# A change to a kernel

A Trainium2 kernel in raw Bass. Each change is traced through the code before it is run; then its result is given, and at the end why.

## The inputs

From the reference program:

~~~python
D_MODEL = 1024
BATCH = 1
SEQ = 1024
DEPTH = 2
GRID_W = 64
Q_BLOCK = 128
HEAD_DIM = 64
EPS = 1e-6
ROPE_THETA = 10000.0
A_HEADS = 8
A_KV_HEADS = 2
A_GROUPS = A_HEADS // A_KV_HEADS
A_Q = A_HEADS * HEAD_DIM
A_KV = A_KV_HEADS * HEAD_DIM
A_OUT = A_Q
B_HEADS = 8
B_NOPE = 64
B_ROPE = 32
B_V = 64
B_Q_LORA = 256
B_KV_LORA = 128
B_OUT = B_HEADS * B_V
C_HEADS = 16
C_KV_HEADS = 4
C_GROUPS = C_HEADS // C_KV_HEADS
C_Q = C_HEADS * HEAD_DIM
C_KV = C_KV_HEADS * HEAD_DIM
WINDOW = 128
EVEN_IN = A_Q + 2 * A_KV + A_OUT + B_Q_LORA + B_KV_LORA + B_ROPE + B_OUT
EVEN_MIX = A_OUT + B_OUT
ODD_IN = C_Q + 2 * C_KV + C_Q
ODD_MIX = C_Q
N_EVEN = (DEPTH + 1) // 2
N_ODD = DEPTH // 2
DEPTH_2 = 1
CHUNK = 64
D_MIX = D_MODEL
D_LRU = D_MIX // 2
LRU_BLOCKS = 8
LRU_BLOCK = D_LRU // LRU_BLOCKS
CONV_WIDTH = 4
LRU_C = 8.0
GLA_HEADS = 4
GLA_DV = (D_MIX - D_LRU) // GLA_HEADS
GLA_DK = GLA_DV // 2
GLA_K = GLA_HEADS * GLA_DK
GLA_V = GLA_HEADS * GLA_DV
GATE_RANK = 16
GATE_TAU = 16.0
def setup_inputs(seed=0):
    out = dict(first_inputs(seed))
    for name, value in second_inputs(seed + 1).items():
        if name != "x":
            out[name + "_2"] = value
    return out
def setup_inputs(seed=0):
    import zlib
    import numpy as np
    out = dict(_drawn_inputs(seed))
    spreads = {}
    factors = {'norm_w': 8.0,
     'a_q_norm': 8.0,
     'a_k_norm': 8.0,
     'b_q_lora_norm': 8.0,
     'b_kv_lora_norm': 8.0,
     'c_sink': 8.0,
     'norm1_2': 2.899,
     'lru_ba_2': 36.326,
     'lru_bi_2': 32.542,
     'gla_b_alpha_2': 8.0,
     'gla_norm_2': 6.818,
     'norm2_2': 4.29,
     'final_norm_2': 7.767,
     'conv_b_2': 3.217}
    for name, (base, spread) in spreads.items():
        noise = np.random.default_rng([zlib.crc32(name.encode()), seed]).standard_normal(out[name].shape)
        drawn = base * np.exp(spread * noise) if base else spread * noise
        out[name] = __import__('jax').numpy.asarray(drawn.astype(out[name].dtype))
    for name, factor in factors.items():
        out[name] = (out[name] * factor).astype(out[name].dtype)
    return out
~~~

## The kernel

This version passes the check below. Parts that the changes do not touch are left out, as marked.

~~~python
from contextlib import ExitStack
import numpy as np
import concourse.bass as bass
from concourse import mybir
F32 = mybir.dt.float32
F32R = mybir.dt.float32r
ALU = mybir.AluOpType
ACT = mybir.ActivationFunctionType
AX_X = mybir.AxisListType.X
P = 128
SEQ = 1024
DM = 1024
TT = SEQ // P
DT = DM // P
HALF = 512
# ... lines 16 to 47 left out
    at = angles(tok, B_ROPE)
# ... lines 49 to 56 left out
    at, where = 0, {}
# ... lines 58 to 61 left out
class Signal:
    def __init__(self, sem, known):
        self.sem, self.known, self.n, self.values = sem, known, 0, {}
    def up(self, *key, by=1):
        self.n += by
        self.values[key] = self.n
        return self.sem, by
    def landed(self, *key):
        return self.up(*key, by=16)
    def at(self, *key):
        return self.sem, (1 if self.known is None else self.known[key])
# ... lines 73 to 79 left out
    def up(self, *key):
        return self.chain.up(self.name, *key)
    def at(self, *key):
        return self.chain.at(self.name, *key)
def rows(i, n=P):
    return slice(i * n, (i + 1) * n)
def halves(h):
    return slice(h * HALF, (h + 1) * HALF)
def build(nc, d, where, known):
    pe, act, dve, pool, sp = nc.tensor, nc.scalar, nc.vector, nc.gpsimd, nc.sync
# ... lines 90 to 95 left out
    def place(name, kb, shape, dt=F32):
        return nc.alloc_sbuf_tensor_at(name, shape, dt, offset=BASE + int(kb * 1024))
# ... lines 98 to 100 left out
    ps = ctx.enter_context(nc.psum_tensor("ps", [P, 8, HALF], F32))
    def pair(b, r=slice(0, P)):
        return ps[r, b:b + 2, :].rearrange("p b n -> p (b n)")
    MOD = place("MOD", 0, [P, 48])
# ... lines 105 to 123 left out
    X = place("X", 3, [P, DT, SEQ])
    SQX = place("SQX", 35, [P, 3, SEQ])
    MIX = place("MIX", 79.5, [P, DT, SEQ])
# ... lines 127 to 130 left out
    HH = place("HH", 143.5, [P, DT, SEQ], F32R)
    HL = place("HL", 175.5, [P, DT, SEQ], F32R)
# ... lines 133 to 135 left out
    FIRST = Stage(X, SQX, HH, HL)
# ... lines 137 to 142 left out
    def tile(*args, **more):
        tiles.append(Tile(*args, **more))
        return len(tiles) - 1
    def cols(w, c0, m=P):
        v = w.rearrange("(k p) n -> p k n", p=P)
        return lambda dst: [(dst, v[:, :, c0:c0 + m])]
# ... lines 149 to 156 left out
    w_high, w_low, w_used = signal("w_high"), signal("w_low"), signal("w_used")
    ev_act, ev_dve = signal("ev_act"), signal("ev_dve")
    def evicted(t):
        return (ev_act if tiles[t].gone == "act" else ev_dve).at(t)
    def sp_weights(t):
        if t >= 2:
            sp.wait_ge(*w_low.at(t - 2))
        raw, _, _ = places(t)
        for dst, src in tiles[t].pieces(raw):
            sp.dma_start(dst, src).then_inc(*w_loaded[t % 2].landed(t))
    def act_high(t):
        raw, high, _ = places(t)
        user = t - 2
        while user >= 0 and tiles[user].own:
            user -= 2
        act.wait_ge(*w_loaded[t % 2].at(t))
        if user >= 0:
            act.wait_ge(*w_used.at(user))
        act.activation(high[:, :, :], raw[:, :, :], ACT.Copy).then_inc(*w_high.up(t))
    def pool_low(t):
        raw, high, low = places(t)
        pool.wait_ge(*w_high.at(t))
        pool.tensor_tensor(low[:, :, :], raw[:, :, :], high[:, :, :].bitcast(F32), ALU.subtract).then_inc(*w_low.up(t))
    def pe_feature(t, k, high, low):
        s, w = t % 2, tiles[t]
        _, wh, wl = places(t)
        if k == 0:
            pe.wait_ge(*w_low.at(t))
# ... lines 185 to 187 left out
        terms = ((both, high), (both, low)) if w.stacked else ((wh, high), (wh, low), (wl, high))
        for n, (wt, x) in enumerate(terms):
            for h in range(2):
                last = pe.matmul(ps[0:w.out, 2 * s + h, :], wt[:, k, :], x[:, k, halves(h)],
                                 start=(k == 0 and n == 0), stop=(k == w.kt - 1 and n == len(terms) - 1))
        if k == w.kt - 1:
            last.then_inc(*w_used.up(t))
        return last
    def pe_tile(t, high, low, made=None, beside=None):
        for k in range(tiles[t].kt):
            if made:
                pe.wait_ge(*made(k))
            pe_feature(t, k, high, low)
            if beside:
                beside(k)
    def pe_tile_freeing(t, high, low, freed):
        for k in range(tiles[t].kt):
            last = pe_feature(t, k, high, low)
            if k < tiles[t].kt - 1:
                last.then_inc(*freed.up(k))
    def pe_two_tiles(first, second, high, low, made):
        for k in range(DT - 2):
            pe.wait_ge(*made(k))
            pe_feature(first, k, high, low)
            pe_feature(second, k, high, low)
        for t in (first, second):
            for k in range(DT - 2, DT):
                pe.wait_ge(*made(k))
                pe_feature(t, k, high, low)
    def act_evict(t, dst, func=ACT.Copy, scale=1.0):
        act.wait_ge(*w_used.at(t))
        act.activation(dst, pair(2 * (t % 2), slice(0, tiles[t].out)), func, scale=scale).then_inc(*ev_act.up(t))
    even_in, odd_in, second_in = d["even_w_in"][0], d["odd_w_in"][0], d["w_in_2"][0]
    EVEN_LAT = [tile(cols(even_in, E_CQ + i * P)) for i in range(3)]
    EVEN_V = tile(cols(even_in, E_V))
    EVEN_KR = tile(cols(even_in, E_KR, B_ROPE), m=B_ROPE, gone="dve", stacked=True)
    QK_ORDER = (4, 0, 1, 2, 3)
    EVEN_QK = [tile(cols(even_in, E_Q + i * P)) for i in QK_ORDER]
    EVEN_GATES = [tile(cols(even_in, c0 + i * P)) for i in range(4) for c0 in (E_GA, E_GB)]
    EVEN_PROJ = EVEN_LAT + [EVEN_V, EVEN_KR] + EVEN_QK + EVEN_GATES
    uq = d["b_w_uq"][0].rearrange("(k p) (h e) -> p k h e", p=P, e=B_NOPE + B_ROPE)
    def nope(i):
        def pieces(dst):
            v = dst.rearrange("p k (h e) -> p k h e", h=2)
            return [(v[:, k, :, :], uq[:, k, 2 * i:2 * i + 2, 0:B_NOPE]) for k in range(2)]
        return pieces
    def ropes(i):
        def pieces(dst):
            v = dst.rearrange("p k (h e) -> p k h e", h=4)
            return [(v[:, k, :, :], uq[:, k, 4 * i:4 * i + 4, B_NOPE:]) for k in range(2)]
        return pieces
    B_PARTS = [("n", 0), ("k", 0), ("r", 0), ("r", 1), ("n", 1), ("k", 1), ("n", 2), ("k", 2), ("n", 3), ("k", 3)]
    uk = d["b_w_uk"][0].rearrange("c h e -> c (h e)")
# ... lines 241 to 247 stand in the diff
    S_LRU = [tile(cols(second_in, S_LX + i * P), gone="dve", own=None if i else LRU_FIRST) for i in range(4)]
    S_Z16 = tile(cols(second_in, S_Z, 16), m=16, gone="dve", stacked=True)
    S_KEY = [tile(cols(second_in, S_K + i * P), gone="dve") for i in range(2)]
    S_VAL = [tile(cols(second_in, S_V + i * P), gone="dve") for i in range(4)]
    S_QRY = [tile(cols(second_in, S_Q + i * P), gone="dve") for i in range(2)]
    S_GATES = [tile(cols(second_in, c0 + i * P), gone="dve") for c0 in (S_LG, S_G) for i in range(4)]
    S_OUT = [tile(cols(d["w_out_2"][0], i * P), gone="dve") for i in range(8)]
    def act_two_tiles(first):
        act_high(first)
        act_high(first + 1)
    sq_made, sq_summed = signal("sq_made"), signal("sq_summed")
    tok_summed, ms_made, sr_made, rc_made = signal("tok_summed"), signal("ms_made"), signal("sr_made"), signal("rc_made")
    spread_made, spread_turned = signal("spread_made"), signal("spread_turned")
    def act_square(n, f, buffer=None, gain=1.0, made=sq_made, summed=sq_summed, at=FIRST):
        buffer = buffer or at.sq
        if f >= 2:
            act.wait_ge(*summed.at(n, f - 2))
        act.activation(buffer[:, f % 2, :], at.x[:, f, :], ACT.Square, scale=gain).then_inc(*made.up(n, f))
    def act_last_square(n, h, buffer=None, gain=1.0, made=sq_made, summed=sq_summed, at=FIRST):
        buffer, f = buffer or at.sq, DT - 1
        act.wait_ge(*summed.at(n, f - 2))
        act.activation(buffer[:, f % 2, halves(h)], at.x[:, f, halves(h)], ACT.Square, scale=gain).then_inc(*made.up(n, f, h))
    def dve_add_last_square(n, h, buffer=SQX, made=sq_made, summed=sq_summed):
        f = DT - 1
        dve.wait_ge(*made.at(n, f, h))
        dve.wait_ge(*summed.at(n, f - 1))
        dve.tensor_tensor(buffer[:, 2, halves(h)], buffer[:, 2, halves(h)], buffer[:, f % 2, halves(h)], ALU.add).then_inc(
            *summed.up(n, f, h))
    def dve_no_squares(n, buffer=SQX, summed=sq_summed):
        dve.memset(buffer[:, 2, :], 0.0).then_inc(*summed.up(n, -1))
    def dve_add_square(n, f, buffer=SQX, made=sq_made, summed=sq_summed):
        dve.wait_ge(*made.at(n, f))
        dve.wait_ge(*summed.at(n, f - 1))
        dve.tensor_tensor(buffer[:, 2, :], buffer[:, 2, :], buffer[:, f % 2, :], ALU.add).then_inc(*summed.up(n, f))
    def pe_stay_awake(n, bank):
        for _ in range(n):
            pe.matmul(ps[:, bank, 0:P], IDENT[:, :], IDENT[:, :], start=True, stop=True)
    def pe_token_sums(n, bank, buffer=SQX, summed=sq_summed, by_halves=True):
        if not by_halves:
            pe.wait_ge(*summed.at(n, DT - 1))
        for t in range(TT):
            if by_halves and t % 4 == 0:
                pe.wait_ge(*summed.at(n, DT - 1, t // 4))
            last = pe.matmul(ps[:, bank, t:t + 1], buffer[:, 2, rows(t)], ONEC[:, 0:1], start=True, stop=True)
# ... lines 292 to 299 left out
    def dve_spread(n, rc, at=FIRST, spot=None):
        spot = at.sq[:, 0, :] if spot is None else spot
        dve.wait_ge(*rc_made.at(n))
        for h in range(2):
            dve.tensor_copy(spot[:, halves(h)].rearrange("p (t n) -> p t n", t=4),
                            rc[:, 4 * h:4 * h + 4].unsqueeze(2).to_broadcast([P, 4, P])).then_inc(*spread_made.up(n, h))
    def pe_spread(n, at=FIRST, spot=None, bank=6):
# ... lines 307 to 313 left out
    def dve_normalize(n, gain, shift, turned=None, at=FIRST, plain=None):
        dve.wait_ge(*spread_turned.at(turned or n))
        for f in range(DT + 1):
# ... lines 317 to 323 left out
            if f:
                p = f - 1
                dve.wait_ge(*n_high.at(n, p))
                dve.scalar_tensor_tensor(at.low[:, p, :], T1[:, p % 2, :], shift[:, p:p + 1] if shift is not None else 0.0,
                                         at.high[:, p, :].bitcast(F32), ALU.add, ALU.subtract).then_inc(*n_low.up(n, p))
# ... lines 329 to 337 left out
    m_high, m_low = signal("m_high"), signal("m_low")
    def act_split_mix(n, mix):
        for f in range(DT):
            act.activation(HH[:, f, :], mix(f), ACT.Copy).then_inc(*m_high.up(n, f))
    def dve_split_mix(n, mix):
        for f in range(DT):
            dve.wait_ge(*m_high.at(n, f))
            dve.tensor_tensor(HL[:, f, :], mix(f), HH[:, f, :].bitcast(F32), ALU.subtract).then_inc(*m_low.up(n, f))
    def dve_last_residual(t, gate=None, at=FIRST):
        f = DT - 1
        dve.wait_ge(*w_used.at(t))
        for h in range(2):
            dve.scalar_tensor_tensor(at.x[:, f, halves(h)], ps[:, 2 * (t % 2) + h, :], gate[:, f:f + 1] if gate is not None else 1.0,
                                     at.x[:, f, halves(h)], ALU.mult, ALU.add).then_inc(*(ev_dve.up(t) if h else ev_dve.up(t, 0)))
    def dve_residual(t, f, gate=None, at=FIRST):
        dve.wait_ge(*w_used.at(t))
        dve.scalar_tensor_tensor(at.x[:, f, :], pair(2 * (t % 2)), gate[:, f:f + 1] if gate is not None else 1.0, at.x[:, f, :],
                                 ALU.mult, ALU.add).then_inc(*ev_dve.up(t))
    def act_out_tiles(ts, n, more=None, at=FIRST):
        for f, t in enumerate(ts):
            if f + 1 < DT:
                act_high(t + 1)
            if f == DT - 1:
                break
            act.wait_ge(*ev_dve.at(t))
            act_square(n, f, at=at)
            if more:
                more(f)
        for h in range(2):
            act.wait_ge(*(ev_dve.at(t) if h else ev_dve.at(t, 0)))
            act_last_square(n, h, at=at)
            if more:
                more(DT - 1, h)
# ... lines 371 to 385 left out
        for name, src, n in of:
# ... lines 387 to 405 left out
    def sp_mod_rows(n):
# ... lines 407 to 409 left out
        sp.dma_start(MKW[:, n % 2, :], d["ada_w"][layer, rows(k), part * DM:(part + 1) * DM]).then_inc(*mk_loaded[n % 2].landed(n))
# ... lines 411 to 428 left out
    def dve_mod_part(m):
# ... lines 430 to 432 left out
        dve.tensor_tensor(MOD[:, c], ps[:, 6, 0:DT], col["ada_b"][:, c], ALU.add).then_inc(*mod_made.up("part", m))
# ... lines 434 to 441 left out
    def sp_start():
        sp.dma_start(IDENT[:, :], const("ident")).then_inc(*ident_in.landed())
# ... lines 444 to 447 left out
        for i, (dst, src) in enumerate(packs):
            sp.dma_start(dst, src).then_inc(*packs_in.landed(i))
        for k in range(DT):
            if k >= 4:
                sp.wait_ge(*awk_used.at(k - 4))
            sp.dma_start(AWK[:, k % 4, :], d["ada_w"][0, rows(k), 0:2 * DM]).then_inc(*awk_loaded[k % 4].landed(k))
# ... lines 454 to 477 left out
    def act_start():
# ... lines 479 to 487 left out
        for f in range(DT):
            act.wait_ge(*x_turned.at(f))
            act.activation(X[:, f, :], pair(2 * (f % 2)), ACT.Copy).then_inc(*x_copied.up(f))
# ... lines 491 to 503 left out
    def dve_scaled(f):
        dve.wait_ge(*x_copied.at(f))
        dve.tensor_tensor(XN[:, f, :], X[:, f, :], pair(6), ALU.mult).then_inc(*xn_made.up(f))
    def dve_start():
# ... lines 508 to 531 left out
        dve.tensor_tensor(MOD[:, 0:16], ps[:, 4, 0:16], col["ada_b"][:, 0:16], ALU.add).then_inc(*mod_made.up(0, "sum", "first"))
        dve.wait_ge(*mod_made.at(0, "sum", "first"))
        dve_mod_gain(0)
    def dve_modulate():
        for f in range(DT + 1):
# ... lines 537 to 542 left out
            if f:
                p = f - 1
                dve.wait_ge(*n_high.at(0, p))
                dve.tensor_tensor(HL[:, p, :], T1[:, p % 2, :], HH[:, p, :].bitcast(F32), ALU.subtract).then_inc(
# ... lines 547 to 571 left out
    CQH, CQL = place("CQH", 35, [P, 2, SEQ], F32R), place("CQL", 15, [P, 2, SEQ], F32R)
    CKH, CKL = place("CKH", 23, [P, 1, SEQ], F32R), place("CKL", 27, [P, 1, SEQ], F32R)
# ... lines 574 to 590 left out
    def sp_swap(r, src, dst, parts, width=16):
# ... lines 592 to 651 left out
    def dve_rope_add(r, dst, cos, sin, rows_=slice(0, P)):
# ... lines 653 to 866 left out
    QN, KN, QR = place("QN", 143.5, [P, 4, SEQ]), place("KN", 159.5, [P, 4, SEQ]), place("QR", 175.5, [P, 2, SEQ])
# ... lines 868 to 888 left out
    def act_query(D, h, piece):
# ... lines 890 to 896 left out
        else:
            src, at = QR[rows(h % 4, 32), h // 4, :], rope_parts_of(h)[piece - 3]
# ... lines 899 to 904 left out
    def rest_query(eng, D, h, piece):
# ... lines 906 to 911 left out
        elif piece == 2:
            eng.wait_ge(*k_high.at(g, h))
            eng.tensor_tensor(D.KS[h % 2][HD - base:2 * HD - base, :], KN[base:base + HD, h // 2, :],
                              D.KS[h % 2][base:base + HD, :].bitcast(F32), ALU.subtract).then_inc(*k_low.up(g, h))
        else:
            src, parts = QR[rows(h % 4, 32), h // 4, :], rope_parts_of(h)
            at = parts[piece - 1]
            eng.wait_ge(*r_high.at(g, h, 1))
            eng.tensor_tensor(D.QRS[h % 2][at:at + 32, :], src, D.QRS[h % 2][parts[0]:parts[0] + 32, :].bitcast(F32),
                              ALU.subtract).then_inc(*r_low.up(g, h, piece - 3))
    def pool_values(D, h):
# ... lines 923 to 929 left out
        pool.tensor_tensor(v[:, :, HD:P], D.values(h), v[:, :, 0:HD].bitcast(F32), ALU.subtract).then_inc(*v_low.up(g, h))
# ... lines 931 to 978 left out
    def dve_dense(D):
        g = D.tag
        for s in range(N + 6):
# ... lines 982 to 985 left out
            if 2 <= s < N + 2:
# ... lines 987 to 989 left out
                for j in range(2):
                    dve.wait_ge(*h_out.at(g, p, j))
                    at = (slice(0, P), slice(4 * j, 4 * j + 4), rows(p % 2))
                    dve.tensor_tensor(D.PTL[p // 2 % 2][at], ps[:, 4 + j, :].rearrange("p (k n) -> p k n", k=4),
                                      D.PTH[p // 2 % 2][at].bitcast(F32), ALU.subtract).then_inc(*l_out.up(g, p, j))
# ... lines 995 to 1099 left out
    def dve_a_key(g):
        dve.wait_ge(*k_high.at("A", g))
        dve.tensor_tensor(A.KS[g][rows(1 - g, HD), :], QKA[rows(g, HD), 4, :], A.KS[g][rows(g, HD), :].bitcast(F32),
                          ALU.subtract).then_inc(*first_lows[1].up("A", g))
# ... lines 1104 to 1116 left out
    def pool_attention_a():
        pool.wait_ge(*va_copied.at())
        pool.wait_ge(*w_used.at(EVEN_PROJ[-1]))
        def beside(s):
            if s in (18, 20):
# ... lines 1122 to 1124 left out
                pool.wait_ge(*w_low.at(t))
            elif s == 22:
                pool.wait_ge(*uv_high.at())
                pool_in_turn()
                pool.tensor_tensor(UVL[:, :], UV[:, :], UVH[:, :].bitcast(F32), ALU.subtract).then_inc(*uv_low.up())
# ... lines 1130 to 1134 left out
    def sp_b_proj():
        for t in B_PROJ[:2]:
            sp_weights(t)
        sp.wait_ge(*w_used.at(EVEN_PROJ[-1]))
        sp.dma_start(UV[:, :], d["b_w_uv"][0].rearrange("c h e -> c (h e)")).then_inc(*uv_in.landed())
# ... lines 1140 to 1153 left out
    def pe_b_proj():
        pe.wait_ge(*e_done.at("A", N - 1))
        pe.wait_ge(*uv_low.at())
        for i, t in enumerate(B_PROJ):
            high, low = (CKH, CKL) if B_PARTS[i][0] == "k" else (CQH, CQL)
# ... lines 1159 to 1162 left out
    def act_b_proj():
        for i, t in enumerate(B_PROJ):
            part, n = B_PARTS[i]
            if 1 <= i < len(B_PROJ) - 1:
                act_high(t + 1)
# ... lines 1168 to 1189 left out
    def pool_b_proj():
        pool_in_turn()
        for t in B_PROJ[2:]:
            pool_low(t)
    def dve_b_proj():
        for r in range(2):
            g, dst = BG[:, (r + 1) % 2, :], QR[:, r, :]
            dve.wait_ge(*swap_landed(B_ROT + r, P))
            dve.tensor_tensor(BT2[:, r, :], BT2[:, r, :], SINB[:, :], ALU.mult).then_inc(*rope_parts.up(f"B{r}", 0))
            dve.tensor_tensor(g, g, COSB[:, :], ALU.mult).then_inc(*rope_parts.up(f"B{r}", 1))
            dve.wait_ge(*rope_parts.at(f"B{r}", 1))
            dve.tensor_tensor(dst, BT2[:, r, :], g, ALU.add).then_inc(*rope_added.up(f"B{r}"))
            if r == 0:
                rest_query(dve, B, 0, 0)
                rest_query(dve, B, 0, 1)
        for piece in (3, 4, 2):
            rest_query(dve, B, 0, piece)
    def act_attention_b():
        def beside(s):
            if s == 16:
                act_high(EVEN_OUT[0])
        act_dense(B, beside)
    def dve_attention_b():
        dve_dense(B)
    def pe_attention_b():
        pe.wait_ge(*vb_copied.at(TT - 1))
        pe_dense(B, [evicted(t) for t in B_PROJ[-2:]])
    def pool_attention_b():
        pool.wait_ge(*vb_copied.at(TT - 1))
        pool.wait_ge(*w_used.at(B_PROJ[-1]))
        def beside(s):
            if s == 18:
                pool_in_turn()
# ... lines 1223 to 1266 stand in the diff
    QC, KC = place("QC", 3, [P, DT, SEQ]), place("KC", 35, [P, 2, SEQ])
    VC, VFC = place("VC", 43, [P, TT, C_KV * HD]), place("VFC", 51, [P, 2, SEQ])
    vc_turned, vc_copied = signal("vc_turned"), signal("vc_copied")
    soft = signal("soft")
    GATE67 = place("GATE67", 103.5, [P, 26, SEQ])
    def mix_of(f):
# ... lines 1273 to 1280 stand in the diff
              SEVEN: ((0, 1), (1, 1), ALU.subtract), SIX: ((1, 0), (0, 0), ALU.subtract)}
    O_PLAIN = {THREE: (0, 0), FOUR: (1, 1)}
    O_SHARES = {ONE: ((0, 0, 1), (1, 1, 1)), TWO: ((1, 0, 1), (1, 1, -1)), THREE: ((0, 1, 1), (1, 1, 1)),
                FOUR: ((0, 0, 1), (1, 0, 1)), FIVE: ((0, 1, 1), (0, 0, -1)), SIX: ((1, 1, 1),), SEVEN: ((0, 0, 1),)}
    EARLY, LATE = ODD_KV[2] % 2, ODD_KV[3] % 2
    O_RAW = place("O_RAW", 79.5, [P, DT, SEQ])
    O_HIGH = place("O_HIGH", 79.5, [P, DT, SEQ], F32R)
    O_S3, O_S3R = place("O_S3", 59, [P, 2, DT // 2, HALF], F32R), place("O_S3R", 67, [P, DT // 2, HALF])
    O_W = [[place("O_W00", 111.5, [P, DT, P]), place("O_W01", 115.5, [P, DT, P])],
           [place("O_W10", 127.5 + 4 * LATE, [P, DT, P]), place("O_W11", 135.5 + 4 * LATE, [P, DT, P])]]
    O_SLOT = (119.5, 123.5, 127.5 + 4 * EARLY, 135.5 + 4 * EARLY)
    O_WH = [place(f"O_WH{i}", kb, [P, DT // 2, P], F32R) for i, kb in enumerate(O_SLOT)]
    O_WL = [place(f"O_WL{i}", kb + 2, [P, DT // 2, P], F32R) for i, kb in enumerate(O_SLOT)]
    O_WS = [place(f"O_WS{i}", kb + 2, [P, DT // 2, P]) for i, kb in enumerate(O_SLOT)]
    GST = place("GST", 51, [P, 2, SEQ])
    O_RSUM = {THREE: O_S3R[:, :, :], SIX: O_RAW[:, K1, T_2], FOUR: O_RAW[:, K2, T_1], ONE: O_RAW[:, K2, T_2], SEVEN: O_RAW[:, K1, T_1]}
    O_X = {THREE: (O_S3[:, 0], O_S3[:, 1]), FIVE: (HH[:, K2, T_2], HL[:, K2, T_2]), TWO: (HH[:, K1, T_1], HL[:, K1, T_1]),
           SIX: (HH[:, K1, T_2], HL[:, K1, T_2]), FOUR: (HH[:, K2, T_1], HL[:, K2, T_1]),
           SEVEN: (O_HIGH[:, K1, T_2], O_HIGH[:, K1, T_1]), ONE: (O_HIGH[:, K2, T_1], O_HIGH[:, K2, T_2])}
    ow_in, od_used = [signal("od_w_in0"), signal("od_w_in1")], signal("od_used")
    od_wsum, od_wlow = signal("od_pool").steps("wsum", "wlow")
    od_raw, od_high, od_whigh, od_copied, gate_made = signal("od_act").steps("raw", "high", "whigh", "copied", "gate")
    od_sum, od_low, od_added = signal("od_dve").steps("sum", "low", "added")
    gates_out = [signal("gates_out0"), signal("gates_out1")]
    gates_in = [signal(f"gates_in{i}") for i in range(C_KV)]
    def od_step(j, o):
        return O_STEPS.index((j, o))
    def od_end(j):
        return len(O_ORDER[j]) * (j + 1) - 1
    def od_sharers(j, g, n):
        return [o for o in O_ORDER[j] if any(share[:2] == (g, n) for share in O_SHARES[o])]
    def od_moved(j, o, g, n):
        return (od_copied if od_sharers(j, g, n)[0] == o else od_added).at(j, o, g, n)
    def od_whole(j, g, n):
        return od_moved(j, od_sharers(j, g, n)[-1], g, n)
    def od_out(j, g, n):
        return GST[:, g, halves(n)] if j < C_KV else QC[:, 2 * (j - C_KV) + g, halves(n)]
    def od_block(j, g, c):
        return O_W[j % 2][g][:, (K1, K2)[c], :]
    def sp_odd_pair(j):
        if j >= 2:
            sp.wait_ge(*od_wlow.at(od_end(j - 2)))
        elif j == 1:
            sp.wait_ge(*w_used.at(ODD_KV[3]))
        else:
            sp.wait_ge(*n_low.at(1, DT - 1))
            sp.wait_ge(*od_raw.at(DT - 1))
        c0 = O_G + 2 * P * j if j < C_KV else O_Q + 2 * P * (j - C_KV)
        for g in range(2):
            for dst, src in cols(odd_in, c0 + g * P)(O_W[j % 2][g][:, :, :]):
                sp.dma_start(dst, src).then_inc(*ow_in[j % 2].landed(j, g))
    def sp_gates_out(j):
        for g in range(2):
            sp.wait_ge(*gate_made.at(j, g))
            sp.dma_start(d["gates"][:, 2 * j + g, :], GST[:, g, :]).then_inc(*gates_out[g].landed(j))
    def sp_gates_in():
        for f in range(8):
            if f == 0:
                sp.wait_ge(*od_used.at(od_step(NB - 1, SEVEN)))
                for g in range(2):
                    sp.wait_ge(*gates_out[g].at(C_KV - 1))
            elif f == 4:
                sp.wait_ge(*od_used.at(od_step(NB - 1, ONE)))
            elif f == 7:
                sp.wait_ge(*od_used.at(od_end(NB - 1)))
            sp.dma_start(mix_of(f), d["gates"][:, f, :]).then_inc(*gates_in[f // 2].landed(f))
# ... lines 1347 to 1353 stand in the diff
        sp.dma_start(SLOPE[:, :], const("slopes")).then_inc(*c_tables.landed(1))
        sp.dma_start(SINK[:, :], d["c_sink"][0:1, :].to_broadcast([P, C_HEADS])).then_inc(*c_tables.landed(2))
        for j in range(NB):
            sp_odd_pair(j)
            if 2 <= j < 2 + C_KV:
                sp_gates_out(j - 2)
        sp_gates_in()
    def pe_odd_free(q):
        j, o = O_STEPS[q]
        for g, n, _ in O_SHARES[o]:
            pe.wait_ge(*od_moved(j, o, g, n))
    def pe_odd_product(q):
        j, o = O_STEPS[q]
        bank = q % 8
        pe.wait_ge(*od_wlow.at(q))
        if q >= 8:
            pe_odd_free(q - 8)
        elif bank < 4:
            pe.wait_ge(*evicted(ODD_KV[2 + (bank // 2 != EARLY)]))
        else:
            pe.wait_ge(*vc_copied.at(bank // 2 - 2))
        high, low = O_X[o]
        for k in range(DT // 2):
            if j == 0 and o in O_RSUM and k % 2 == 0:
                pe.wait_ge(*od_low.at(o, k // 2))
            for m, (w, x) in enumerate(((O_WH, high), (O_WH, low), (O_WL, high))):
                last = pe.matmul(ps[:, bank, :], w[q % ORING][:, k, :], x[:, k, :], start=(k == 0 and m == 0),
                                 stop=(k == DT // 2 - 1 and m == 2))
        last.then_inc(*od_used.up(q))
    def pe_odd_proj():
        pe_two_tiles(ODD_KV[0], ODD_KV[1], HH, HL, lambda k: n_low.at(1, k))
        pe_tile(ODD_KV[2], HH, HL)
        pe_tile(ODD_KV[3], HH, HL)
        for q in range(len(O_STEPS)):
            pe_odd_product(q)
            if q < 2:
                pe.wait_ge(*ev_act.at(ODD_KV[2 + q]))
# ... lines 1391 to 1393 left out
    def act_odd_high(o):
        for i in range(2):
            act.wait_ge(*od_sum.at(o, i))
            if o == THREE:
                act.wait_ge(*w_used.at(ODD_KV[0]))
            elif o in (SIX, FOUR):
                act.wait_ge(*w_used.at(ODD_KV[3]))
            else:
                act.wait_ge(*od_low.at(SIX if o == SEVEN else FOUR, i))
            c = slice(2 * i, 2 * i + 2)
            act.activation(O_X[o][0][:, c, :], O_RSUM[o][:, c, :], ACT.Copy).then_inc(*od_high.up(o, i))
    def act_odd_weight(q):
        j, o = O_STEPS[q]
        if o in O_SUMS:
            act.wait_ge(*od_wsum.at(q))
            src = O_WS[q % ORING][:, :, :]
        else:
            act.wait_ge(*ow_in[j % 2].at(j, 1))
            if q >= ORING:
                act.wait_ge(*od_used.at(q - ORING))
            else:
                act.wait_ge(*w_used.at(ODD_KV[2]))
                act.wait_ge(*w_low.at(ODD_KV[3]))
            src = od_block(j, *O_PLAIN[o])
        act.activation(O_WH[q % ORING][:, :, :], src, ACT.Copy).then_inc(*od_whigh.up(q))
    def act_odd_copies(q):
        j, o = O_STEPS[q]
        act.wait_ge(*od_used.at(q))
        for g, n, sign in O_SHARES[o]:
            if od_sharers(j, g, n)[0] == o:
# ... lines 1424 to 1429 left out
                act.activation(od_out(j, g, n), ps[:, q % 8, :], ACT.Copy, scale=float(sign)).then_inc(*od_copied.up(j, o, g, n))
# ... lines 1431 to 1435 left out
    def act_odd_proj():
        act_two_tiles(ODD_KV[0])
        def plain(f):
            act.activation(O_RAW[:, f, :], T1[:, f % 2, :], ACT.Identity, bias=MOD[:, 24 + f:25 + f]).then_inc(*od_raw.up(f))
# ... lines 1440 to 1471 left out
    def pool_odd_sum(q):
# ... lines 1473 to 1476 left out
        pool.wait_ge(*ow_in[j % 2].at(j, 1))
        if q >= ORING:
            pool.wait_ge(*od_used.at(q - ORING))
        else:
            pool.wait_ge(*w_used.at(ODD_KV[2]))
            pool.wait_ge(*w_low.at(ODD_KV[3]))
        pool.tensor_tensor(O_WS[q % ORING][:, :, :], od_block(j, *a), od_block(j, *b), op).then_inc(*od_wsum.up(q))
    def pool_odd_low(q):
        j, o = O_STEPS[q]
        pool.wait_ge(*od_whigh.at(q))
        src = O_WS[q % ORING][:, :, :] if o in O_SUMS else od_block(j, *O_PLAIN[o])
        pool.tensor_tensor(O_WL[q % ORING][:, :, :], src, O_WH[q % ORING][:, :, :].bitcast(F32),
                           ALU.subtract).then_inc(*od_wlow.up(q))
    def pool_odd_proj():
# ... lines 1491 to 1497 left out
        pool.wait_ge(*od_wlow.at(od_end(NB - 1)))
# ... lines 1499 to 1502 left out
    def dve_odd_sum(o):
        for i in range(2):
            c, e = slice(2 * i, 2 * i + 2), slice(DT // 2 + 2 * i, DT // 2 + 2 * i + 2)
            r11, r12, r21, r22 = O_RAW[:, c, T_1], O_RAW[:, c, T_2], O_RAW[:, e, T_1], O_RAW[:, e, T_2]
            if o == THREE:
                dve.wait_ge(*od_raw.at(DT // 2 + 2 * i + 1))
                dve.wait_ge(*w_used.at(ODD_KV[0]))
                a, b, op = r12, r22, ALU.subtract
            elif o == SIX:
                dve.wait_ge(*od_sum.at(THREE, i))
# ... lines 1513 to 1515 left out
            elif o == ONE:
                dve.wait_ge(*od_sum.at(THREE, i))
                a, b, op = r11, r22, ALU.add
            else:
                for before in (SIX, FOUR, ONE):
                    dve.wait_ge(*od_sum.at(before, i))
                a, b, op = r21, r22, ALU.add
            dve.tensor_tensor(O_RSUM[o][:, c, :], a, b, op).then_inc(*od_sum.up(o, i))
    def dve_odd_low(o):
        for i in range(2):
            c = slice(2 * i, 2 * i + 2)
            dve.wait_ge(*od_high.at(o, i))
            dve.tensor_tensor(O_X[o][1][:, c, :], O_RSUM[o][:, c, :], O_X[o][0][:, c, :].bitcast(F32),
                              ALU.subtract).then_inc(*od_low.up(o, i))
    def dve_odd_adds(q):
        j, o = O_STEPS[q]
        for g, n, sign in O_SHARES[o]:
            sharers = od_sharers(j, g, n)
            i = sharers.index(o)
            if i:
                dve.wait_ge(*od_used.at(q))
                for share in O_SHARES[o]:
                    if od_sharers(j, *share[:2])[0] == o:
                        dve.wait_ge(*od_copied.at(j, o, *share[:2]))
                dve.wait_ge(*od_moved(j, sharers[i - 1], g, n))
                dve.tensor_tensor(od_out(j, g, n), od_out(j, g, n), ps[:, q % 8, :],
                                  ALU.add if sign > 0 else ALU.subtract).then_inc(*od_added.up(j, o, g, n))
# ... lines 1543 to 1592 left out
    def dve_first_query(t):
        dve.wait_ge(*c_query_high.at(t))
        dve.tensor_tensor(C_QL[:, t, :], QC[:, t, :], C_QH[t][:, :].bitcast(F32), ALU.subtract).then_inc(*c_query_low0.up(t))
    def dve_first_keys(r):
        dve.wait_ge(*c_key_high.at(0, r))
        dve.tensor_tensor(C_KL[0][rows(r, HD), :], KC[0:HD, 0, :], C_KH[0:HD, 0, :].bitcast(F32),
                          ALU.subtract).then_inc(*c_key_low0.up(0, r))
    NG = C_KV * TT
    NU = 2 * NG
    C_KH, C_QL = place("C_KH", 59, [P, C_KV, SEQ], F32R), place("C_QL", 3, [P, DT, SEQ], F32R)
    C_KL = [place(f"C_KL{i}", kb, [P, SEQ], F32R) for i, kb in enumerate((107.5, 149.75, 153.75, 157.75))]
    C_QH = [place(f"C_QH{i}", kb, [P, SEQ], F32R) for i, kb in enumerate((51, 55, 161.75, 165.75))]
    C_VS = place("C_VS", 169.75, [P, 2, TT, P], F32R)
    C_PTH, C_PTL = place("C_PTH", 177.75, [P, 2, 3, 4, P], F32R), place("C_PTL", 189.75, [P, 2, 3, 4, P], F32R)
# ... lines 1607 to 1629 left out
    def pe_c_scores(u):
        g, p = u // 2, u % 2
        i, n = g // TT, g % TT
        lo, hi, _ = window(n)
# ... lines 1634 to 1638 left out
        high, low = C_QH[t % 4], C_QL[:, t, :]
# ... lines 1640 to 1647 left out
    def pe_c_turn(u):
        p = u % 2
        lo, hi, _ = window(u // 2 % TT)
# ... lines 1651 to 1665 left out
    def pe_c_values(g):
        i, n = g // TT, g % TT
        lo, hi, _ = window(n)
# ... lines 1669 to 1679 left out
        last = len(O_STEPS)
# ... lines 1681 to 1712 left out
    def of_pair(u, pt):
        lo, hi, _ = window(u // 2 % TT)
# ... lines 1715 to 1717 left out
    def dve_c_low(u):
        low, turned = of_pair(u, C_PTL)
        high, _ = of_pair(u, C_PTH)
# ... lines 1721 to 1737 left out
    def dve_c_add(g):
# ... lines 1739 to 1741 left out
        for e in range(2):
            high, low = (x.rearrange("p (t e n) -> p e t n", t=2, e=2)[:, e]
# ... lines 1744 to 1780 left out
    def act_c_raise(u, j):
        g, hd = u // 2, 2 * (u % 2) + j
        lo, hi, _ = window(g % TT)
# ... lines 1784 to 1789 left out
    def act_c_high(u):
        high, turned = of_pair(u, C_PTH)
# ... lines 1792 to 1977 left out
    VT, SS, VG = place("VT", 3, [P, TT, GLA_V]), place("SS", 19, [P, 2, NCH, P]), place("VG", 19, [P, 4, SEQ])
    ZT, INS, LA0 = place("ZT", 35, [P, SEQ]), place("INS", 39, [P, SEQ]), place("LA0", 43, [P, SEQ])
    BD, LX, QG = place("BD", 47, [P, 4, 2, P]), place("LX", 51, [P, 2, SEQ + 3]), place("QG", 51, [P, 2, SEQ])
    CV, RG, INV, AG, E2 = (place(n, 59.25 + 4 * i, [P, SEQ]) for i, n in enumerate(("CV", "RG", "INV", "AG", "E2")))
    IG = place("IG", 103.5, [P, SEQ])
    GATE = place("GATE", 71.25, [P, 2, SEQ])
# ... lines 1984 to 1989 left out
    Q_SCALE = (GLA_K // GLA_HEADS) ** -0.5
# ... lines 1991 to 2230 left out
    def dve_evict_scaled(j):
        t = S_PROJ[j]
        dst, scale = (GATE[:, j % 2, :], 1.0) if j >= 13 else (QG[:, j - 11, :], Q_SCALE) if j >= 11 else (VG[:, j - 7, :], 1.0) \
# ... lines 2234 to 2295 left out
    def dve_state(c):
        for f in range(2):
            bank = 4 + 2 * (c % 2) + f
# ... lines 2299 to 2397 left out
        act_out_tiles(S_OUT, 3, more, at=LAST)
# ... lines 2399 to 2414 left out
        dve_last_residual(t, at=LAST)
# ... lines 2416 to 2420 left out
    NPAIR, NPROD, RING, HK, NPLAIN = D_FF // P, 7, 6, DT // 2, 2
# ... lines 2422 to 2425 left out
    WSR = place("WSR", 95, [P, RING, HK, P])
# ... lines 2427 to 2488 left out
    def act_weight_high(j, o):
        q = at_use(j, o)
        if is_sum(j, o):
            act.wait_ge(*ws_sum.at(q))
            src = WSR[:, q % RING, :, :]
        else:
# ... lines 2495 to 2497 left out
            src = w_block(*plain_block(j, o))
        act.activation(WSH[:, q % RING, :, :], src, ACT.Copy).then_inc(*ws_high.up(q))
    def pool_weight_low(j, o):
        q = at_use(j, o)
        src = WSR[:, q % RING, :, :] if is_sum(j, o) else w_block(*plain_block(j, o))
# ... lines 2503 to 2637 left out
        for i, dst in enumerate({M3: (CG[:, N2], CU[:, N2]), M5: (CG[:, N1],), M2: (CU[:, N1],)}[o]):
# ... lines 2639 to 2731 left out
    def dve_add(j, name, after, dst, a, b, op=ALU.add, copied=None, waits=()):
# ... lines 2733 to 2738 left out
    def dve_after(j, o):
        bank = [ps[:, b, :] for b in range(4)]
# ... lines 2741 to 2945 left out
def kernel(**inputs):
# ... lines 2947 to 2958 left out
    _, known = program(None)
    nc, _ = program(known)
    r = run_bass_kernel_spmd(nc, [{f"in_{name}": a for name, a in arrays.items()}], core_ids=[0])
    return r.results[0]["out_x"]
~~~

## The check

Each version is built for the chip and then run in the instruction-level simulator with its race detector on. The run must end, and the outputs must be finite and agree with the reference within bounds. A version can fail by a data race, a semaphore race, a deadlock, NaN or inf, wrong values, a read of memory that it has not written, or a refusal by the build. The simulator fills memory that was never written with NaN and refuses most reads of bytes that still belong to an earlier tile. The race detector takes semaphore waits and drains, with what follows from them, as order. Queue order serves between TensorE's matmuls and transposes, except in the row-tile case below; on another engine it does not order a compute instruction's write after an earlier compute instruction's read, whatever the distance. It also counts as data races, when nothing orders them, two engines on one PSUM bank and 32-partition quadrant, reads included; two matmuls from different row tiles of one tiling mode into one bank and quadrant; and two Pool instructions in which different Q7 cores both read or both write the same 16 partitions, the cores being counted from each operand's start partition. A wait on an engine's compute instruction covers its earlier compute instructions. Most reads of SBUF or PSUM bytes last written under another tensor's name are refused, padding included.

## Change 1, to the kernel above

~~~diff
--- before.py
+++ after.py
@@ -241,7 +241,7 @@
     B_PROJ = [tile(cols(uk, i * P), kt=1) if part == "k" else tile((nope if part == "n" else ropes)(i), kt=2)
               for part, i in B_PARTS]
     EVEN_FIRST, ODD_FIRST = own_places("EVEN_FIRST", 111.5, 115.5, 63), own_places("ODD_FIRST", 35, 39, 47)
-    EVEN_OUT = [tile(cols(d["even_w_out"][0], i * P), gone="dve", own=None if i else EVEN_FIRST) for i in range(8)]
+    EVEN_OUT = [tile(cols(d["even_w_out"][0], i * P), gone="dve", own=None if i else EVEN_FIRST) for i in range(2)]
     KEYS_FIRST, LRU_FIRST = own_places("KEYS_FIRST", 59, 63, 67), own_places("LRU_FIRST", 67.25, 71.25, 75.25)
     ODD_KV = [tile(cols(odd_in, O_K + i * P), own=None if i else KEYS_FIRST) for i in range(4)]
     ODD_OUT = [tile(cols(d["odd_w_out"][0], i * P), gone="dve", own=None if i else ODD_FIRST) for i in range(8)]
@@ -1223,44 +1223,232 @@
                 pool_low(EVEN_OUT[0])
                 pool.wait_ge(*w_low.at(EVEN_OUT[0]))
         pool_dense(B, beside)
+    ONE, TWO, THREE, FOUR, FIVE, SIX, SEVEN = range(1, 8)
+    ORING, K1, K2, T_1, T_2 = 4, slice(0, DT // 2), slice(DT // 2, DT), halves(0), halves(1)
+    E_PAIRS = ((2, 3), (4, 5), (7, 6))
+    E_ORDER = [(THREE, FIVE, TWO, SIX, FOUR, SEVEN, ONE)] * 2 + [(THREE, FIVE, TWO, SIX, FOUR, ONE, SEVEN)]
+    E_STEPS = [(j, o) for j in range(len(E_PAIRS)) for o in E_ORDER[j]]
+    NE = len(E_STEPS)
+    SLOT_0, SLOT_1 = (EVEN_OUT[1] + 1) % 2, EVEN_OUT[1] % 2
+    E_W = [[place("E_W00", 119.5 + 4 * SLOT_0, [P, DT, P]), place("E_W01", 111.5, [P, DT, P])],
+           [place("E_W10", 127.5 + 4 * SLOT_1, [P, DT, P]), place("E_W11", 135.5 + 4 * SLOT_1, [P, DT, P])]]
+    E_SLOT = (127.5 + 4 * SLOT_0, 135.5 + 4 * SLOT_0, 115.5, 119.5 + 4 * SLOT_1)
+    E_WH = [place(f"E_WH{i}", kb, [P, DT // 2, P], F32R) for i, kb in enumerate(E_SLOT)]
+    E_WL = [place(f"E_WL{i}", kb + 2, [P, DT // 2, P], F32R) for i, kb in enumerate(E_SLOT)]
+    E_WS = [place(f"E_WS{i}", kb + 2, [P, DT // 2, P]) for i, kb in enumerate(E_SLOT)]
+    E_S3, E_S3R = place("E_S3", 47, [P, 2, DT // 2, HALF], F32R), place("E_S3R", 55, [P, DT // 2, HALF])
+    NGATE = place("NGATE", 1.875, [P, DT])
+    def e_bank(q):
+        return (q + 4) % 8
+    def e_end(j):
+        return 7 * (j + 1) - 1
+    def e_block(j, g, c):
+        return E_W[j % 2][g][:, (K1, K2)[c], :]
+    def e_operand(o):
+        return (E_S3[:, 0], E_S3[:, 1]) if o == THREE else O_X[o]
+    def e_raw_sum(o):
+        return E_S3R[:, :, :] if o == THREE else O_RSUM[o]
+    def e_shares(q):
+        j, o = E_STEPS[q]
+        return [(j, o, g, n) for g, n, _ in O_SHARES[o]]
+    def e_last(j, g, n):
+        return [o for o in E_ORDER[j] if any(share[:2] == (g, n) for share in O_SHARES[o])][-1]
+    def sp_even_pair(j):
+        if j == 2:
+            sp.wait_ge(*od_wlow.at("e", e_end(0)))
+        elif j == 1:
+            sp.wait_ge(*w_used.at(EVEN_OUT[1]))
+        else:
+            sp.wait_ge(*w_low.at(EVEN_OUT[0]))
+        for g, f in enumerate(E_PAIRS[j]):
+            for dst, src in cols(d["even_w_out"][0], f * P)(E_W[j % 2][g][:, :, :]):
+                sp.dma_start(dst, src).then_inc(*ow_in[j % 2].landed("e", j, g))
     def sp_even_out():
         sp.wait_ge(*rope_added.at("B1"))
         sp_weights(EVEN_OUT[0])
         sp.wait_ge(*mixed.at("B", N // 2 - 1))
         sp_weights(EVEN_OUT[1])
+        sp_even_pair(0)
         sp.dma_start(X[:, :, :], d["spill"]).then_inc(*x_back.landed(0))
-        for t in EVEN_OUT[2:]:
-            sp_weights(t)
+        sp_even_pair(1)
+        sp_even_pair(2)
+    def pe_even_product(q):
+        j, o = E_STEPS[q]
+        bank = e_bank(q)
+        pe.wait_ge(*od_wlow.at("e", q))
+        if q >= 8:
+            for share in e_shares(q - 8):
+                pe.wait_ge(*od_added.at("e", *share))
+        elif bank < 4:
+            pe.wait_ge(*ev_dve.at(EVEN_OUT[0] if bank // 2 == EVEN_OUT[0] % 2 else EVEN_OUT[1]))
+        high, low = e_operand(o)
+        for k in range(DT // 2):
+            if j == 0 and o in O_RSUM and k % 2 == 0:
+                pe.wait_ge(*od_low.at("e", o, k // 2))
+            for m, (w, x) in enumerate(((E_WH, high), (E_WH, low), (E_WL, high))):
+                last = pe.matmul(ps[:, bank, :], w[q % ORING][:, k, :], x[:, k, :], start=(k == 0 and m == 0),
+                                 stop=(k == DT // 2 - 1 and m == 2))
+        last.then_inc(*od_used.up("e", q))
     def pe_even_out():
         pe.wait_ge(*e_done.at("B", N - 1))
         pe_stay_awake(14, 2 * (EVEN_OUT[0] % 2))
-        for f, t in enumerate(EVEN_OUT):
-            pe_tile(t, HH, HL, made=(lambda k: m_low.at(0, k)) if f == 0 else None)
-        pe_stay_awake(8, 4)
+        pe_tile(EVEN_OUT[0], HH, HL, made=lambda k: m_low.at(0, k))
+        pe_tile(EVEN_OUT[1], HH, HL)
+        for q in range(NE):
+            pe_even_product(q)
+        for share in e_shares(NE - 8):
+            pe.wait_ge(*od_added.at("e", *share))
+        pe_stay_awake(8, e_bank(NE))
         pe_token_sums(1, 4)
         pe_stay_awake(5, 5)
         pe_spread(1)
         pe_stay_awake(13, 0)
+    def act_even_sum_high(o):
+        for i in range(2):
+            act.wait_ge(*od_sum.at("e", o, i))
+            if o in (SIX, FOUR):
+                act.wait_ge(*w_used.at(EVEN_OUT[1]))
+            elif o != THREE:
+                act.wait_ge(*od_low.at("e", SIX if o == SEVEN else FOUR, i))
+            c = slice(2 * i, 2 * i + 2)
+            act.activation(e_operand(o)[0][:, c, :], e_raw_sum(o)[:, c, :], ACT.Copy).then_inc(*od_high.up("e", o, i))
+    def act_even_weight(q):
+        j, o = E_STEPS[q]
+        if o in O_SUMS:
+            act.wait_ge(*od_wsum.at("e", q))
+            src = E_WS[q % ORING][:, :, :]
+        else:
+            act.wait_ge(*ow_in[j % 2].at("e", j, 1))
+            if q >= ORING:
+                act.wait_ge(*od_used.at("e", q - ORING))
+            src = e_block(j, *O_PLAIN[o])
+        act.activation(E_WH[q % ORING][:, :, :], src, ACT.Copy).then_inc(*od_whigh.up("e", q))
+    def act_even_squares(q):
+        j, o = E_STEPS[q]
+        if j < 2 and o == E_ORDER[j][-1]:
+            for g, f in enumerate(E_PAIRS[j]):
+                for n in range(2):
+                    act.wait_ge(*od_added.at("e", j, e_last(j, g, n), g, n))
+                act_square(1, f)
+        elif j == 2 and o == ONE:
+            for n in range(2):
+                act.wait_ge(*od_added.at("e", j, e_last(j, 1, n), 1, n))
+            act_square(1, DT - 2)
+        elif j == 2 and o == SEVEN:
+            for n in (1, 0):
+                act.wait_ge(*od_added.at("e", j, e_last(j, 0, n), 0, n))
+                act_last_square(1, n)
     def act_even_out():
         act.wait_ge(*mixed.at("B", N // 2 - 1))
         act_split_mix(0, lambda f: MIX[:, f, :])
-        act_out_tiles(EVEN_OUT, 1)
+        act_high(EVEN_OUT[1])
+        act_even_weight(0)
+        act_even_weight(1)
+        act_even_sum_high(THREE)
+        act_even_weight(2)
+        act_even_sum_high(SIX)
+        act_even_sum_high(FOUR)
+        for f, t in enumerate(EVEN_OUT):
+            act.wait_ge(*ev_dve.at(t))
+            act_square(1, f)
+        act_even_sum_high(SEVEN)
+        act_even_sum_high(ONE)
+        for q in range(NE):
+            if q + ORING - 1 < NE:
+                act_even_weight(q + ORING - 1)
+            act_even_squares(q)
         act_root(1)
+    def pool_even_sum(q):
+        j, o = E_STEPS[q]
+        if o not in O_SUMS:
+            return
+        a, b, op = O_SUMS[o]
+        pool.wait_ge(*ow_in[j % 2].at("e", j, 1))
+        if q >= ORING:
+            pool.wait_ge(*od_used.at("e", q - ORING))
+        elif q == 2:
+            pool.wait_ge(*w_used.at(EVEN_OUT[0]))
+        elif q == 3:
+            pool.wait_ge(*w_low.at(EVEN_OUT[1]))
+        pool.tensor_tensor(E_WS[q % ORING][:, :, :], e_block(j, *a), e_block(j, *b), op).then_inc(*od_wsum.up("e", q))
+    def pool_even_low(q):
+        j, o = E_STEPS[q]
+        pool.wait_ge(*od_whigh.at("e", q))
+        src = E_WS[q % ORING][:, :, :] if o in O_SUMS else e_block(j, *O_PLAIN[o])
+        pool.tensor_tensor(E_WL[q % ORING][:, :, :], src, E_WH[q % ORING][:, :, :].bitcast(F32),
+                           ALU.subtract).then_inc(*od_wlow.up("e", q))
     def pool_even_out():
         pool_in_turn()
-        for t in EVEN_OUT[1:]:
-            pool_low(t)
+        pool_low(EVEN_OUT[1])
+        pool_even_sum(0)
+        for q in range(NE):
+            if q + 1 < NE:
+                pool_even_sum(q + 1)
+            pool_even_low(q)
+    def dve_even_sum(o):
+        for i in range(2):
+            c, e = slice(2 * i, 2 * i + 2), slice(DT // 2 + 2 * i, DT // 2 + 2 * i + 2)
+            r11, r12, r21, r22 = O_RAW[:, c, T_1], O_RAW[:, c, T_2], O_RAW[:, e, T_1], O_RAW[:, e, T_2]
+            if o in (SIX, ONE):
+                dve.wait_ge(*od_sum.at("e", THREE, i))
+            elif o == SEVEN:
+                for before in (SIX, FOUR, ONE):
+                    dve.wait_ge(*od_sum.at("e", before, i))
+            a, b, op = {THREE: (r12, r22, ALU.subtract), SIX: (r11, r12, ALU.add), FOUR: (r21, r11, ALU.subtract),
+                        ONE: (r11, r22, ALU.add), SEVEN: (r21, r22, ALU.add)}[o]
+            dve.tensor_tensor(e_raw_sum(o)[:, c, :], a, b, op).then_inc(*od_sum.up("e", o, i))
+    def dve_even_low(o):
+        for i in range(2):
+            c = slice(2 * i, 2 * i + 2)
+            dve.wait_ge(*od_high.at("e", o, i))
+            dve.tensor_tensor(e_operand(o)[1][:, c, :], e_raw_sum(o)[:, c, :], e_operand(o)[0][:, c, :].bitcast(F32),
+                              ALU.subtract).then_inc(*od_low.up("e", o, i))
+    def dve_even_adds(q):
+        j, o = E_STEPS[q]
+        dve.wait_ge(*od_used.at("e", q))
+        for g, n, sign in O_SHARES[o]:
+            f = E_PAIRS[j][g]
+            sharers = [p for p in E_ORDER[j] if any(share[:2] == (g, n) for share in O_SHARES[p])]
+            i = sharers.index(o)
+            if i:
+                dve.wait_ge(*od_added.at("e", j, sharers[i - 1], g, n))
+            gate = MOD[:, 16 + f:17 + f] if sign > 0 else NGATE[:, f:f + 1]
+            dve.scalar_tensor_tensor(X[:, f, halves(n)], ps[:, e_bank(q), :], gate, X[:, f, halves(n)], ALU.mult,
+                                     ALU.add).then_inc(*od_added.up("e", j, o, g, n))
+    def dve_even_squares(q):
+        j, o = E_STEPS[q]
+        if j and o == E_ORDER[j][2]:
+            for f in E_PAIRS[j - 1]:
+                dve_add_square(1, f)
+        elif j == 2 and o == SEVEN:
+            dve_add_square(1, DT - 2)
+            for n in (1, 0):
+                dve_add_last_square(1, n)
     def dve_even_out():
         dve.wait_ge(*mixed.at("B", N // 2 - 1))
+        dve.tensor_scalar(NGATE[:, :], MOD[:, 16:24], -1.0, None, ALU.mult).then_inc(*od_sum.up("gate"))
         dve_split_mix(0, lambda f: MIX[:, f, :])
+        dve_even_sum(THREE)
+        dve_even_low(THREE)
+        dve_even_sum(SIX)
+        dve_even_sum(FOUR)
+        dve_even_low(SIX)
+        dve_even_low(FOUR)
         dve_no_squares(1)
         dve.wait_ge(*x_back.at(0))
-        for f, t in enumerate(EVEN_OUT[:-1]):
+        for f, t in enumerate(EVEN_OUT):
             dve_residual(t, f, MOD[:, 16:24])
-            dve_add_square(1, f)
-        dve_last_residual(EVEN_OUT[-1], MOD[:, 16:24])
-        for h in range(2):
-            dve_add_last_square(1, h)
+        dve_even_sum(ONE)
+        dve_even_sum(SEVEN)
+        dve_even_low(SEVEN)
+        dve_even_low(ONE)
+        dve.wait_ge(*od_sum.at("gate"))
+        for q in range(NE):
+            dve_even_adds(q)
+            if q == 1:
+                for f in range(2):
+                    dve_add_square(1, f)
+            dve_even_squares(q)
         dve.wait_ge(*tok_summed.at(1))
         dve_inverse_root(1, ps[:, 4, 0:TT], RC)
         dve_spread(1, RC)
@@ -1273,8 +1461,7 @@
         return GATE67[:, 25 * (f - 6), :] if f >= 6 else MIX[:, f, :]
     def mix_pair(i, n):
         return GATE67[:, 0:26:25, rows(n)] if i == C_KV - 1 else MIX[:, 2 * i:2 * i + 2, rows(n)]
-    NB, ORING, K1, K2, T_1, T_2 = 8, 4, slice(0, DT // 2), slice(DT // 2, DT), halves(0), halves(1)
-    ONE, TWO, THREE, FOUR, FIVE, SIX, SEVEN = range(1, 8)
+    NB = 8
     O_ORDER = [(THREE, FIVE, TWO, SIX, FOUR, SEVEN, ONE)] * (NB - 1) + [(SEVEN, ONE, THREE, FIVE, TWO, SIX, FOUR)]
     O_STEPS = [(j, o) for j in range(NB) for o in O_ORDER[j]]
     O_SUMS = {FIVE: ((0, 0), (0, 1), ALU.add), TWO: ((1, 0), (1, 1), ALU.add), ONE: ((0, 0), (1, 1), ALU.add),
@@ -1347,7 +1534,7 @@
     def sp_odd_proj():
         for t in ODD_KV[:3]:
             sp_weights(t)
-        sp.wait_ge(*ev_dve.at(EVEN_OUT[-1]))
+        sp.wait_ge(*od_added.at("e", 2, SEVEN, 0, 0))
         sp.dma_start(d["spill"], X[:, :, :]).then_inc(*x_spilled.landed(1))
         sp_weights(ODD_KV[3])
         sp.dma_start(AWAY[:, :], const("away")).then_inc(*c_tables.landed(0))
~~~

### Trace

1. The hunks in order.
 - EVEN_OUT shrinks from 8 tiles to 2.
 - New E_* places: weights at 111.5 to 143.5 KiB, `E_S3` and `E_S3R` at 47 to 63, `NGATE` at 1.875. New step lists: 21 products over banks `(q + 4) % 8`.
 - New `sp_even_pair`, with `ow_in` keys "e".
 - New `pe_even_product`, and rewritten even-out routines for PE, ACT, Pool and DVE. They use the `od_*` signals and `O_X`, `O_RSUM` and `O_RAW`.
 - ONE..SEVEN, ORING, K1, K2, T_1 and T_2 move earlier; `NB = 8` stays.
 - `sp_odd_proj` waits on `od_added.at("e", 2, SEVEN, 0, 0)` before spilling X.

2. Sizes and overlaps. `E_S3` is [P,2,4,512] at 4 bytes, so 16 KiB over 47..63. `E_S3R` is 8 KiB over 55..63, exactly `E_S3[:, 1]`. For THREE the low half is computed in place: it reads `E_S3R` and writes `E_S3[:, 1]`. PE then reads that half as `E_S3`, its last writer. `E_WS` and `E_WL` share bytes the same way. EVEN_FIRST's low at 63 starts where `E_S3` ends. `NGATE` takes 1920..1952 bytes. MOD ends at 192; places between are in lines 105 to 123, left out.

3. Weights. Could pair 0 overwrite a live tile? `E_W01` at 111.5 is EVEN_FIRST's raw, and `sp.wait_ge(*w_low.at(EVEN_OUT[0]))` puts both of its readers first. Pair 1 lands on the high and low of EVEN_OUT[1], behind `w_used.at(EVEN_OUT[1])`. Pair 2 waits for `od_wlow` at step 6, the last low of pair 0. Each pair posts 32 on its semaphore, and consumers wait on the g = 1 value, which is the full total, so no partial count can satisfy them.

4. Ring slots. q=0 and q=1 use the high and low slots of the parity EVEN_OUT[0] would have had. Pool waited for `w_used.at(B_PROJ[-1])` in attention B. q=2 (TWO) writes `E_WS2` at 117.5 after `w_used.at(EVEN_OUT[0])`. q=3 (SIX) writes at the raw of EVEN_OUT[1] after its `w_low`. q=4 waits for `od_used` of q=0, and q=20 for q=16. The slots close.

5. PSUM. q=0..3 use banks 4..7, q=4..7 use banks 0..3, q=8 uses bank 4 again, and q=20 uses bank 0. Banks 0..3 wait for the matching `ev_dve`; from q=8 on, all `od_added` shares of q-8 are awaited. After the loop `e_bank(21)` is 1, last used by q=13, and the shares of `NE - 8` = 13 are awaited. Token sums in bank 4 follow the squares, which need the final adds. No open bank conflict.

6. Could the engines wait in a circle? ACT runs weight 0, weight 1, THREE, weight 2, SIX, FOUR, then the squares of the two plain tiles. Weight 1 needs Pool's `pool_even_sum(1)`, issued before `pool_even_low(0)`. Weight 2 needs w_used of EVEN_OUT[0], which needs only the split mix. SIX and FOUR need w_used of EVEN_OUT[1], whose high ACT made beforehand. DVE reaches the residuals after the SIX and FOUR lows. No cycle appears.

7. Arithmetic. SEVEN reads r21 and r22 after FOUR left r21-r11 and ONE left r11+r22. Their sum is r21+r22, as intended. Negative shares use `NGATE`, computed from MOD 16:24 and awaited through `od_sum.at("gate")`. Within one (g, n), the adds chain through `od_added` of the previous sharer.

8. Who writes the source of the sums, and under what name? `dve_even_sum` begins:
 `r11, r12, r21, r22 = O_RAW[:, c, T_1], O_RAW[:, c, T_2], ...`
 `O_RAW = place("O_RAW", 79.5, [P, DT, SEQ])` has the bytes of `MIX = place("MIX", 79.5, [P, DT, SEQ])`: both cover 79.5..111.5. At this point those bytes hold the attention mix. The lines just before read it as MIX: `act_split_mix(0, lambda f: MIX[:, f, :])` and `dve_split_mix(0, lambda f: MIX[:, f, :])`. By the check's own rule those reads pass only if the bytes were last written under MIX.

9. Could some write under the name O_RAW come between? The printed whole-tensor fill is `act.activation(O_RAW[:, f, :], T1[:, f % 2, :], ...)` inside `act_odd_proj`. It waits on nothing in the even layer and belongs to the next layer's normalized input. In `dve_even_out` the sequence is the `NGATE` write, `dve_split_mix`, then at once `dve_even_sum(THREE)`. Split mix writes only HL, and ACT's part writes only HH. For THREE, i=0, the first operation subtracts `O_RAW[:, 4:6, 512:1024]` from `O_RAW[:, 0:2, 512:1024]` and writes `E_S3R[:, 0:2, :]`. Its inputs are therefore MIX bytes read as O_RAW.

10. Does a wait or an equal layout excuse it? The wait `mixed.at("B", N // 2 - 1)` orders the data and the shapes agree, so the numbers would be right. The check states the refusal by tensor name, however, and neither shape nor order changes the name. `GATE67` reads and writes keep their own name through `mix_of`, and `O_HIGH` is written by ACT before PE reads it. The O_RAW read is a different case, since no write under that name comes before it.

11. Remaining overwrites. SIX writes `O_RAW[:, K1, T_2]`, which split mix and THREE read earlier; `od_sum.at("e", THREE, i)` covers both. FOUR writes K2, T_1 after SIX's waits on the same queue. ONE replaces r22 after waiting on THREE again. The X spill waits for `("e", 2, SEVEN, 0, 0)`. In the last group's order SEVEN is last and has the single share (0, 0), so that is DVE's last add to X and covers the earlier ones.

12. Weighing. Steps 3 to 7 and 11 close on waits that are present. Step 8 stands on every schedule: the first `dve_even_sum(THREE)` reads bytes last written as MIX through O_RAW. It is met right after the mix is split, before any of the new products can finish. The forecast is a refused read of another tensor's bytes. What remains uncertain is only the omitted lines, such as a place of `NGATE` that is not free.

Verdict before the run: it reads memory that it has not written, or goes out of bounds (chance of passing: 10 in 100).

### Result

The version read memory that it had not written, or went out of bounds.

~~~text
RuntimeError: Attempt to read data for sbuf tensor O_RAW_197 (id: 154) accessed memory that's potentially conflicting with
  - MIX_78 (line 97, 
~~~

## Trying a fix

Steps 8 and 9 found it: `O_RAW_197` (id 154) is `dve_even_sum`'s source, `MIX_78` (line 97, then cut) the last writer. Sums before SEVEN need `MIX`; SEVEN needs `O_RAW`. Separately, `sp_odd_proj` loads `ODD_KV` over live `E_S3` and ring bytes; its wait must come first.

~~~diff
--- before.py
+++ after.py
@@ -1389,5 +1389,6 @@
         for i in range(2):
             c, e = slice(2 * i, 2 * i + 2), slice(DT // 2 + 2 * i, DT // 2 + 2 * i + 2)
-            r11, r12, r21, r22 = O_RAW[:, c, T_1], O_RAW[:, c, T_2], O_RAW[:, e, T_1], O_RAW[:, e, T_2]
+            raw = O_RAW if o == SEVEN else MIX
+            r11, r12, r21, r22 = raw[:, c, T_1], raw[:, c, T_2], raw[:, e, T_1], raw[:, e, T_2]
             if o in (SIX, ONE):
                 dve.wait_ge(*od_sum.at("e", THREE, i))
@@ -1533,7 +1534,7 @@
             sp.dma_start(mix_of(f), d["gates"][:, f, :]).then_inc(*gates_in[f // 2].landed(f))
     def sp_odd_proj():
+        sp.wait_ge(*od_added.at("e", 2, SEVEN, 0, 0))
         for t in ODD_KV[:3]:
             sp_weights(t)
-        sp.wait_ge(*od_added.at("e", 2, SEVEN, 0, 0))
         sp.dma_start(d["spill"], X[:, :, :]).then_inc(*x_spilled.landed(1))
         sp_weights(ODD_KV[3])
~~~

THREE, SIX, FOUR and ONE read blocks still last written as `MIX`; SEVEN reads the two blocks that FOUR and ONE wrote as `O_RAW`. The moved wait follows the last product, so `KEYS_FIRST` at 59 KiB and the raw of `ODD_KV[1]` no longer overwrite operands. That wait needs nothing later from the SP queue, so no circle arises. The remaining risk is an overlap with left-out places, such as `NGATE` or `E_S3`. Chance of passing: 77 in 100.

The patched version passed the check.

The pass bears out the `MIX` reads; no run tested the moved wait alone, and the patched version was not run on a chip. The `MIX` hunk renames reads at the same addresses, so for the reported fault it only quiets the check. The moved wait orders more than needed: for `E_S3`, `ODD_KV[0]` needs only `od_used` of q=14, and the patch gives up loading beside the last products. That `ODD_KV[1]` hits ring bytes rests on left-out tile places, and that the load of `ODD_KV[0]` goes to 59 KiB rests on the left-out `own_places`.

## Why change 1 failed

The deciding rule is the check's own: most reads of bytes last written under another tensor's name are refused, this DVE read among them, even where address, shape and values agree. In the printed lines of the kernel before the change `O_RAW` was read only in the odd layer, after its fill in `act_odd_proj`, behind `od_raw`.

By the code, only the checker objects to this read: the layouts are equal and the DVE waits for `mixed.at("B", N // 2 - 1)` and each `m_high` before the sums. The failing version was not run on a chip.

The trace in hindsight. Step 8 decided it, and step 9 gave the first refused instruction. The message also settles step 10's question whether equal layout and a wait excuse the name.

Step 6 is false in "which needs only the split mix": `w_used` of `EVEN_OUT[0]` also needs `w_low` of that tile and, before it on the PE queue, `e_done.at("B", N - 1)`. No cycle follows from that.

Step 9 is false in "It waits on nothing in the even layer": earlier on the same queue in `act_odd_proj`, `act_high(ODD_KV[1])` waits for `w_used.at(EVEN_OUT[1])`. The fill still comes after the first sums, because `act_even_out` waits for them before it.

Step 10 is false in "`O_HIGH` is written by ACT before PE reads it": ACT writes only the high parts, `[:, K1, T_2]` and `[:, K2, T_1]`; `dve_even_low` writes `[:, K1, T_1]` and `[:, K2, T_2]`.

Step 4's "The slots close" and step 12's "Steps 3 to 7 and 11 close on waits that are present" miss the next user of these bytes, and so does step 11's list of remaining overwrites. In the failing version `sp_weights` for `ODD_KV[0]` waits only for `w_low.at(EVEN_OUT[0])`, and the last printed wait on the products before it in the SP routines is `od_wlow` of step 6. `KEYS_FIRST` begins at 59, inside `E_S3` (47 to 63), which PE still reads for THREE at q=14. `ODD_KV[1]` likely returns to a tile place that the ring borrows, behind only `w_low.at(EVEN_OUT[1])`. The patched version puts one wait, on the last add, before these loads. Step 12 is therefore also false in that only omitted lines remained uncertain. The first run stopped at the name, so no run showed this hazard.

Step 5's "No open bank conflict" rests partly on left-out lines: beyond the reads of banks 4 and 5 in `dve_dense`, the users of banks 4 to 7 in attention B are not printed. Steps 3 and 4 assume the order of `own_places` and the normal tile places, also left out.

To carry over. When a routine of a later stage is copied to an earlier one and keeps an alias of a shared region, check under which name those bytes were last written at the new point, for the first read and for every later one. Then check that the next stage's loads are ordered after the last use of every place the copy borrows.
